# A change to a kernel

A Trainium2 kernel in raw Bass. Each change is traced through the code before it is run; then its result is given, and at the end why.

## The inputs

From the reference program:

~~~python
D_MODEL = 1024
BATCH = 1
SEQ = 512
DEPTH = 1
DEC_BATCH = 8
DEC_SEQ = 1
PAST_LEN = 2048
PAGE_SIZE = 128
N_HEADS = 16
HEAD_DIM = 64
N_KV_HEADS = 4
GROUP = N_HEADS // N_KV_HEADS
WINDOW = 128
BLOCK = 128
ROPE_THETA = 500000.0
ROPE_DIM = HEAD_DIM // 4
Q_WIDTH = N_HEADS * HEAD_DIM
KV_WIDTH = N_KV_HEADS * HEAD_DIM
POOL_WINDOWS = (2, 4, 8, 16)
POOL_GROUPS = 4
POOL_WIDTH = D_MODEL // 2
POOL_GROUP_DIM = POOL_WIDTH // POOL_GROUPS
POOL_STATE = max(POOL_WINDOWS) - 1
N_MEM = 256
MEM_HEADS = 4
MEM_HEAD_DIM = 64
MEM_WIDTH = MEM_HEADS * MEM_HEAD_DIM
N_BRANCHES = 3
IN_SIZES = (Q_WIDTH, KV_WIDTH, KV_WIDTH, POOL_WIDTH, MEM_WIDTH, N_BRANCHES * D_MODEL)
IN_WIDTH = sum(IN_SIZES)
N_EXPERT_GROUPS = 4
EXPERTS_PER_GROUP = 4
N_EXPERTS = N_EXPERT_GROUPS * EXPERTS_PER_GROUP
TOP_K_INNER = 2
D_EXPERT = 512
ALPHA = (2.0 * DEPTH) ** 0.25
BETA = (8.0 * DEPTH) ** -0.25
LN_EPS = 1e-5
kernel_name = 'hybrid_swa_pool_memxattn_hmoe_step'
~~~

The reference program's inputs, by name, type and shape:

~~~text
x_prompt: float32 [1, 512, 1024]
x_sample: float32 [8, 1, 1024]
cache_win_k: float32 [1, 8, 128, 4, 64]
cache_win_v: float32 [1, 8, 128, 4, 64]
state_pool: float32 [1, 8, 15, 512]
cache_mem_k: float32 [1, 8, 256, 4, 64]
cache_mem_v: float32 [1, 8, 256, 4, 64]
mem_prompt: float32 [1, 256, 1024]
w_in: float32 [1, 1024, 5376]
sinks: float32 [1, 16]
w_pool_mix: float32 [1, 4, 128, 128]
pool_scale: float32 [1, 512]
w_mem_k: float32 [1, 1024, 256]
w_mem_v: float32 [1, 1024, 256]
w_branch_a: float32 [1, 1024, 1024]
w_branch_b: float32 [1, 512, 1024]
w_branch_c: float32 [1, 256, 1024]
w_out: float32 [1, 1024, 1024]
ln1_g: float32 [1, 1024]
ln1_b: float32 [1, 1024]
w_group: float32 [1, 1024, 4]
b_group: float32 [1, 4]
w_router: float32 [1, 1024, 4, 4]
b_router: float32 [1, 4, 4]
w_gate: float32 [1, 16, 1024, 512]
w_up: float32 [1, 16, 1024, 512]
w_down: float32 [1, 16, 512, 1024]
ln2_g: float32 [1, 1024]
ln2_b: float32 [1, 1024]
~~~

## The kernel

This version passes the check below. Parts that the changes do not touch are left out, as marked.

~~~python
from contextlib import ExitStack
import concourse.bass as bass
from concourse import mybir
F32 = mybir.dt.float32
F32R = mybir.dt.float32r
I32 = mybir.dt.int32
BF16 = mybir.dt.bfloat16
ALU = mybir.AluOpType
ACT = mybir.ActivationFunctionType
AX = mybir.AxisListType
P = 128
D = 1024
KD = D // P
# ... lines 14 to 16 left out
TT = 5
TR = T // TT
# ... lines 19 to 25 left out
NE = NG * EG
DE = 512
CAP = P
# ... lines 29 to 39 left out
C_ID, C_ROT, C_COS, C_SIN, C_MASK = 0, 128, 256, 776, 1296
C_POOL, C_UP, C_ONE, C_I4, C_I16, C_B1, C_TOK, C_BM, C_I8, C_END = (
    1552, 1616, 1720, 1848, 1852, 1868, 1884, 1889, 1897, 1905)
NCH = NE + NOVER
G_LT, G_BK, G_CH, G_ROW, G_END = 0, 256, 272, 272 + NCH + 1, 272 + NCH + 1 + CAP
Q_SINK, Q_SINKR, Q_PSC, Q_BIAS, Q_END = 0, 16, 17, 21, 41
def decoder_step(nc, a, o):
    ctx = ExitStack()
    with ctx:
        def sem(name):
            return ctx.enter_context(nc.semaphore(name))
        def at(name, offset, shape, dt=F32):
            return nc.alloc_sbuf_tensor_at(name, shape, dt, offset=offset)
        RING, X, Z, OAL = 16512, 74880, 109120, 142400
        OB, OC, ML, CON, PRM, VV, TAIL = 159040, 175680, 184000, 200640, 208320, 211200, 222464
        SL = MPW * 4
# ... lines 56 to 70 left out
        con = at("con", CON, [P, C_END])
# ... lines 72 to 91 left out
        stat = at("stat", TAIL + 512, [P, 2, 8, 4])
        nsink = at("nsink", TAIL + 768, [P, 17])
        kvrow = at("kvrow", TAIL + 1024, [P, 512])
# ... lines 95 to 100 left out
        srow = at("srow", TAIL + 3072, [P, 264])
        scol = at("scol", TAIL + 4160, [P, P + NS])
        pcol = at("pcol", TAIL + 4704, [P, P])
        pnew = at("pnew", TAIL + 5216, [P, P])
        sstat = at("sstat", TAIL + 5728, [P, 16])
        qsp = at("qsp", TAIL + 5792, [P, 2, 2, NS, GRP])
        cqp = at("cqp", TAIL + 6304, [P, 2, 2, NS])
        kns = at("kns", TAIL + 6432, [P, 2, NS])
        urow = at("urow", TAIL + 3072, [P, 512])
# ... lines 110 to 113 left out
        hall = at("hall", RING + 2 * SL, [TR, TT, D])
# ... lines 115 to 117 left out
        lnb = at("lnb", VV + 4096, [P, D])
        lstat = [at(f"lstat{s}", VV + 8192 + s * 128, [P, 32]) for s in range(2)]
        R0 = ML
        K0 = VV + 8448
        K1 = TAIL + 5120
        gb16 = at("gb16", TAIL, [2 * KD, P])
        wgb = at("wgb", K1, [P, 2, KD, 20])
        brow = at("brow", K1 + 1280, [P, 20])
        l1stat = [at(f"l1stat{t}", TAIL + t * 96, [P, 24]) for t in range(TT)]
# ... lines 127 to 133 stand in the diff
        rankc = at("rankc", K1 + 640, [TR, TT, NE])
        tokm = at("tokm", K1 + 1152, [TR, 2, TT])
        both = rt("both", 11, [TR, TT, NE], BF16)
        upperb, onesb = at("upperb", K0 + 1216, [TR, TR], BF16), at("onesb", K0 + 1440, [TR, TR], BF16)
        m1, m2, i1, i2 = (rt(n, 12 + k, [TR, TT]) for k, n in enumerate(("m1", "m2", "i1", "i2")))
        w12 = at("w12", K0, [TR, 2, TT])
        picked = at("picked", R0 + 18 * 320, [TR, 2, TT, NE])
        slotf = rt("slotf", 20, [TR, 2, TT])
        oc, excl, incl = (at(n, K1 + 960 + 64 * i, [TR, NE]) for i, n in enumerate(("oc", "excl", "incl")))
        tots = at("tots", K1 + 1216, [TR, NE])
        ltri = at("ltri", TAIL + 4096, [TR, NE, NE])
        ocl = at("ocl", K0 + 1216, [TR, NE, NE])
        ovf, ovi = at("ovf", K0 + 1216, [TR, 8, NE]), at("ovi", K1 + 1280, [TR, 8])
        rcon = at("rcon", R0 + 34 * 320, [P, G_END])
        chunkr = at("chunkr", R0 + 47 * 320, [TR, 2, TT, NE], F32R)
        chunkw = at("chunkw", R0 + 40 * 320, [TR, 2, TT, NE])
        rowhot = at("rowhot", TAIL, [TR, 2, TT, CAP], F32R)
        ove = at("ove", K0 + 128, [P, 16], I32)
        slots = at("slots", K0 + 192, [P, NCH], I32)
        dest = at("dest", K0 + 288, [P, NCH], I32)
        wslot = at("wslot", K0 + 384, [P, NCH])
        spare = at("spare", K0 + 480, [P, NCH])
# ... lines 156 to 163 left out
        bhot = at("bhot", B0, [TR, 2, TT, CAP], F32R)
# ... lines 165 to 175 left out
        xethi = at("xethi", E0 + 4096, [P, KD, P], F32R)
        xetlo = at("xetlo", E0 + 8192, [P, KD, P], F32R)
        xethi1 = at("xethi1", E0 + 22528, [P, KD, P], F32R)
        xetlo1 = at("xetlo1", TAIL, [P, KD, P], F32R)
# ... lines 180 to 184 left out
        yout = [at("yout0", E0 + 22528, [P, D]), at("yout1", TAIL, [P, D])]
# ... lines 186 to 188 left out
        pick = [at(f"pick{q}", CON + 4 * c, [P, TT, TR], F32R) for q, c in enumerate((C_COS, C_SIN))]
        hthi2 = at("hthi2", E0 + 4096, [P, 4, P], F32R)
        htlo2 = at("htlo2", E0 + 8192, [P, 4, P], F32R)
        iotar = at("iotar", TAIL + 6432, [P, TR])
        destf = at("destf", TAIL + 6848, [P, 2])
        fsum, fmean, fsq, fvar, froot, fadj, frstd, fshift = (
            at(f"fln{n}", TAIL + 4096 + 32 * n, [P, TT]) for n in range(8))
# ... lines 196 to 198 left out
        ps = ctx.enter_context(nc.psum_tensor("ps", [P, 8, 512], F32))
# ... lines 200 to 230 left out
        h_ps, h_sum, h_stat, h_root, h_fac, h_nrm, h_gain, h_done, h_last, h_sent = (sem(n) for n in (
            "h_ps", "h_sum", "h_stat", "h_root", "h_fac", "h_nrm", "h_gain", "h_done", "h_last", "h_sent"))
        ht_ps, ht_out, lg_ps, lg_out = sem("ht_ps"), sem("ht_out"), sem("lg_ps"), sem("lg_out")
        rc_in, rd, gd_ok, dist_ok, r_exp, both_ok, rank_ps, list_ok, over_ok = (sem(n) for n in (
            "rc_in", "rd", "gd_ok", "dist_ok", "r_exp", "both_ok", "rank_ps", "list_ok", "over_ok"))
        slot_ps, slot_ok, wslot_ok = sem("slot_ps"), sem("slot_ok"), sem("wslot_ok")
# ... lines 237 to 239 left out
        slc_ok, xet_ps, xet_hi, xet_lo = (sem(n) for n in ("slc_ok", "xet_ps", "xet_hi", "xet_lo"))
        xe_in, y_sent = [sem(f"xe_in{q}") for q in range(2)], sem("y_sent")
# ... lines 242 to 245 left out
        f_init, f_again, f_sum, f_sq, f_stat, f_root, f_fac, f_nrm, f_gain, f_done, f_last, f_sent = (sem(n) for n in (
            "f_init", "f_again", "f_sum", "f_sq", "f_stat", "f_root", "f_fac", "f_nrm", "f_gain", "f_done", "f_last",
# ... lines 248 to 273 left out
        def both_dims(src, n):
            return src.rearrange("p (a n) -> p a n", a=1).broadcast_to([TR, TT, n])
# ... lines 276 to 281 left out
        def _(sp):
# ... lines 283 to 287 left out
            def piece(n, src, width, first=False):
                if not first:
# ... lines 290 to 320 left out
            def half_cache(dst, src, q, arrived):
                for t in range(2):
                    sp.dma_start(dst[q][:, :, :].rearrange("p (b t) d -> p b t d", t=2)[:, :, t, :],
                                 src[:, 4 * q:4 * q + 4, t, :]).then_inc(arrived, 16)
# ... lines 325 to 356 left out
            sp.dma_start(lng[:, :], a["ln1_g"].broadcast_to([P, D])).then_inc(ln_in, 16)
            sp.dma_start(lnb[:, :], a["ln1_b"].broadcast_to([P, D])).then_inc(ln_in, 16)
# ... lines 359 to 365 left out
            def expert_piece(n, s, src, first=False):
                if not first:
                    sp.wait_ge(ehi_ok, n + 1 - ER)
                    sp.wait_ge(elo_ok, n + 1 - ER)
                sp.dma_start(eraw[s][:, :], src).then_inc(eraw_in[s], 16)
            wg = a["w_gate"].rearrange("e (p h k) n -> e h p (k n)", h=2, k=4)
            wu = a["w_up"].rearrange("e (p h k) n -> e h p (k n)", h=2, k=4)
            wd = a["w_down"].rearrange("e (p h k) n -> e h p (k n)", h=2, k=2)
            def of(w, e, h):
                return w[bass.ds(e, 1), h].rearrange("a p n -> (a p) n")
            for n in range(2):
                sp.wait_ge(hi_split, N_O + 3 + n)
                sp.wait_ge(lo_split, N_O + 3 + n)
                expert_piece(n, n, wg[0, n], True)
            sp.wait_ge(h_sum, TT + 1)
            sp.dma_start(rcon[:, :], a["route_consts"]).then_inc(rc_in, 16)
            expert_piece(2, 2, wu[0, 0], True)
            for n in range(2):
# ... lines 384 to 397 stand in the diff
                expert_piece(12 + n, n, wu[2, n])
            for n in range(2):
                expert_piece(14 + n, 2 + n, wd[1, n])
            def weights(e, odd):
                n = 6 * odd - 2
                for k, w in enumerate((wg, wg, wu, wu)):
                    expert_piece(6 * e - 2 + k, (n + k) % ER, of(w, e, k % 2))
                for k in range(2):
                    expert_piece(6 * e + 2 + k, (n + 4 + k) % ER, of(wd, e - 1, k))
# ... lines 407 to 410 left out
            for k in range(2):
                expert_piece(6 * NE - 2 + k, ER - 2 + k, wd[NE - 1, k])
            sp.wait_ge(xet_ps, NE)
# ... lines 414 to 416 left out
            def sums(t, arrived):
                sp.dma_start(res[t][:, :], f_dram[t * TR:t * TR + TR, :]).then_inc(arrived, 16)
            for t in range(TT):
                sums(t, eraw_in[t])
            sp.dma_start(lng[:, :], a["ln2_g"].broadcast_to([P, D])).then_inc(ln_in, 16)
            sp.dma_start(lnb[:, :], a["ln2_b"].broadcast_to([P, D])).then_inc(ln_in, 16)
            sp.wait_ge(over_ok, 1)
            n_over = sp.value_load(ove[0:1, 8:9], min_val=0, max_val=NOVER)
            with sp.If(n_over > 0):
                with sp.Fori(0, NOVER) as j:
                    e = sp.value_load(ove[0:1, bass.ts(j, 1)], min_val=0, max_val=NE - 1)
                    with sp.If(j < n_over):
                        for k, w in enumerate((wg, wg, wu, wu, wd, wd)):
# ... lines 430 to 444 left out
        def _(ac):
# ... lines 446 to 448 left out
            def split(n, s, width, arrived, first=False, out=None):
                ac.wait_ge(raw_in[s], arrived)
                if not first:
                    ac.wait_ge(piece_used, n - 1)
                ac.activation(whi[s][:, 0:width] if out is None else out, raw[s][:, 0:width], ACT.Copy)\
# ... lines 454 to 650 left out
            for t in range(TT):
# ... lines 652 to 658 left out
                ac.activation(hall[:, t, :], hall[:, t, :], ACT.Identity, bias=ls[:, 20:21], scale=ls[:, 18:19])\
                  .then_inc(h_nrm, 1)
            def esplit(n, s, arrived, first=False):
                ac.wait_ge(eraw_in[s], arrived)
                if not first:
                    ac.wait_ge(e_used, n - 2)
                ac.activation(ehi[s % 3][:, :], eraw[s][:, :], ACT.Copy).then_inc(ehi_ok, 1)
            def xet(c, hi=xethi):
                ac.wait_ge(xet_ps, c + 1)
                ac.activation(hi[:, :, :].rearrange("p (a k) c -> p a (k c)", a=2), ps[:, 4:6, :], ACT.Copy)\
                  .then_inc(xet_hi, 1)
# ... lines 670 to 675 left out
            def y_copy(c, q, ready, sent=None):
                ac.wait_ge(e_used, ready)
                if sent is not None:
# ... lines 679 to 688 left out
            def expert(i, odd, y=True, more=True):
                e = 2 * i + odd
                def piece(e, k):
                    esplit(6 * e + k, 6 * odd + k, 16 * i + 16)
                piece(e, 0)
                if y:
                    y_copy(e - 2, odd, 6 * e - 2, None if y == "first" else 16 * (e - 3))
# ... lines 696 to 700 left out
                if more:
                    xet(e + 1)
# ... lines 703 to 709 left out
            esplit(0, 0, 16, True)
            esplit(1, 1, 16, True)
            ac.wait_ge(gd_ok, 1)
            ac.activation(gd[:, :, :], gd[:, :, :], ACT.Exp).then_inc(r_exp, 1)
# ... lines 714 to 716 left out
            esplit(2, 2, 16, True)
            xet(0)
            esplit(3, 3, 16)
            gated(0, 2)
            xet(1, xethi1)
            esplit(4, 4, 16)
            esplit(5, 5, 16)
            expert(0, 1, False)
            ac.wait_ge(wslot_ok, 1)
            for odd in range(2):
                expert(1, odd, "first")
# ... lines 728 to 737 left out
            with ac.If(n_over > 0):
                ac.wait_ge(wslot_ok, 2)
                with ac.Fori(0, NOVER) as j:
                    with ac.If(j < n_over):
                        n, c = 6 * j + 6 * NE, j + NE
                        xet(c)
                        arrived = 16 * j + 16 * (NE // 2 + 1)
                        for k in range(4):
                            esplit(n + k, 6 + k, arrived)
                        gated(c, n + 2)
                        for k in range(4, 6):
                            esplit(n + k, 6 + k, arrived)
# ... lines 750 to 780 left out
        def _(pe):
# ... lines 782 to 793 left out
            def product(outs, parts, start=True, stop=True, first=False):
                for n, out in enumerate(outs):
                    for k, (sh, sl, mh, ml) in enumerate(parts):
                        if first and n == 0:
# ... lines 798 to 811 left out
            def z_piece(n, s, first=False):
                pe.wait_ge(lo_split, n + 1)
                for u in range(2):
                    if not first:
                        pe.wait_ge(z_out, 2 * n + u - 1)
                    last = product(tokens(u), [(cols(whi[s], 8 * u + k), cols(wlo[s], 8 * u + k), xk(xhi, k), xk(xlo, k))
                                               for k in range(KD)], first=first and u == 0)
# ... lines 819 to 897 left out
            PRODUCTS = ((None, None, KD),) * 3 + ((oahi, oalo, 8), (obhi, oblo, 4), (ochi, oclo, 2))
            def block_of(n):
                return (A, n) if n < MT // 2 else (B, n - MT // 2)
            def merge(i, products=range(6), first=False):
                for u in products:
                    hi, lo, nk = PRODUCTS[u]
# ... lines 904 to 906 left out
                    if first:
# ... lines 908 to 927 left out
                    for half in range(2):
                        for k in range(nk):
# ... lines 930 to 934 left out
                            else:
                                mh, ml = by_half(hi[:, k, :])[half], by_half(lo[:, k, :])[half]
# ... lines 937 to 992 left out
            def sample(i):
# ... lines 994 to 1015 left out
                if i == S_PV:
                    pe.wait_ge(sw_act, 3)
                    pe.wait_ge(winv_in, 16)
                    for p in range(2):
                        out = ps[:, 7, 3 * P + 64 * p:3 * P + 64 * p + 64]
                        pe.matmul(out, v[0:NS, NB, p * P:p * P + P], pnew[0:NS, 64 * p:64 * p + 64],
                                  start=p == 0, stop=False, skip_group_check=True)
                if S_PV <= i <= S_OUT:
                    for p in range(2):
                        out = ps[:, 7, 3 * P + 64 * p:3 * P + 64 * p + 64].rearrange("q (a b j) -> q a b j", a=2, b=NS)
                        prob = pcol[:, 64 * p:64 * p + 64].rearrange("q (a b j) -> q a b j", a=2, b=NS)
                        for b in range(2 * (i - S_PV), 2 * (i - S_PV) + 2):
                            last = pe.matmul(out[:, :, b, :], cach_v[:, b, p * P:p * P + P], prob[:, :, b, :],
                                             start=False, stop=b == NS - 1, skip_group_check=True)
# ... lines 1030 to 1160 left out
            def turn(t, half=None):
                if half is None:
# ... lines 1163 to 1167 left out
                for k in range(KD) if half is None else range(4 * half, 4 * half + 4):
                    last = pe.transpose(ps[:, 4 + k // 4, (k % 4) * TR:(k % 4) * TR + TR],
                                        hall[:, t, k * P:k * P + P], ident[0:TR, 0:TR])
# ... lines 1171 to 1189 left out
            halves_of_last()
            turn(TT - 1, 1)
            logits(TT - 1)
            pe.wait_ge(both_ok, 1)
            flat = both[:, :, :].rearrange("p t n -> p (t n)")
            pe.matmul(ps[0:TR, 7, 0:TT * NE], upperb[:, :], flat, start=True, stop=False, skip_group_check=True)
            for u in range(TT):
                last = pe.matmul(ps[0:TR, 7, (u + 1) * NE:(TT + 1) * NE].rearrange("p (t n) -> p t n", n=NE),
# ... lines 1198 to 1227 stand in the diff
                        pe.matmul(ps[:, bank, :], hi[:, k, :], ehi[s[j]][:, w], start=k == 0, stop=False)
                        pe.matmul(ps[:, bank, :], lo[:, k, :], ehi[s[j]][:, w], start=False, stop=False)
                        last = pe.matmul(ps[:, bank, :], hi[:, k, :], elo[s[j]][:, w], start=False, stop=k == KD - 1)
                    last.then_inc(e_used, 1)
            def hidt(c, first=False):
                pe.wait_ge(hid_ok, c + 1)
                if not first:
                    pe.wait_ge(hidt_hi, c)
# ... lines 1236 to 1240 left out
            def down(c, n, s, first=False, taken=None, bank=2, hi=hthi, lo=htlo, between=None):
                pe.wait_ge(hidt_hi, c + 1)
                pe.wait_ge(hidt_lo, c + 1)
                if not first:
                    pe.wait_ge(y_out, c if taken is None else taken)
                for j in range(2):
                    pe.wait_ge(elo_ok, n + j + 1)
                    for q in range(2):
                        f = 2 * j + q
                        for h in range(2):
                            w = slice(q * D + h * 512, q * D + h * 512 + 512)
                            pe.matmul(ps[:, bank + h, :], hi[:, f, :], ehi[s[j]][:, w], start=f == 0, stop=False)
                            pe.matmul(ps[:, bank + h, :], lo[:, f, :], ehi[s[j]][:, w], start=False, stop=False)
                            last = pe.matmul(ps[:, bank + h, :], hi[:, f, :], elo[s[j]][:, w], start=False, stop=f == 3)
                    last.then_inc(e_used, 1)
                    if j == 0 and between is not None:
                        hidt(between)
            def expert(i, odd, first=False, more=True, hi=xethi, lo=xetlo):
                e = 2 * i + odd
                pe.wait_ge(xet_hi, e + 1)
                pe.wait_ge(xet_lo, e + 1)
                wide(6 * e - 2, (1, 2), 0, free=(act_ok, e), hi=hi, lo=lo)
# ... lines 1263 to 1276 stand in the diff
                expert(i, 1)
            expert(NE // 2 - 1, 0)
            expert(NE // 2 - 1, 1, more=False)
            pe.wait_ge(act_ok, NE)
            pe.wait_ge(hid_ok, NE)
            down(NE - 1, 6 * NE - 2, (1, 2), taken=ADDED, bank=0, hi=hthi2, lo=htlo2)
            pe.wait_ge(over_ok, 1)
            n_over = pe.value_load(ove[0:1, 8:9], min_val=0, max_val=NOVER)
# ... lines 1285 to 1291 stand in the diff
                for n in range(2 * TT):
                    last = pe.matmul(ps[:, 7, 2 * P:2 * P + NOVER], bhot[:, n // TT, n % TT, :].bitcast(F32),
                                     bonw[:, n // TT, n % TT, :], start=n == 0, stop=n == 2 * TT - 1)
                last.then_inc(slot_ps, 1)
                pe.wait_ge(y_hi, 3)
                pe.wait_ge(y_lo, 3)
                with pe.Fori(0, NOVER) as j:
                    with pe.If(j < n_over):
                        n, c = 6 * j + 6 * NE, j + NE
                        xet(c, 0, 16 * j + 16 * (NE // 2) + 16)
                        pe.wait_ge(xet_hi, c + 1)
                        pe.wait_ge(xet_lo, c + 1)
                        wide(n, (0, 1), 0, free=(act_ok, c))
                        wide(n + 2, (2, 0), 1, free=(hid_ok, c))
# ... lines 1306 to 1333 left out
        def _(ve):
            ve.wait_ge(xt_hi, 1)
            ve.tensor_tensor(xlo[:, 0:KD * T].rearrange("p (k t) -> p k t", k=KD)[:, :, SEQ:T],
                             ps[:, 3, 0:KD * NS].rearrange("p (k t) -> p k t", k=KD),
                             xhi[:, 0:KD * T].rearrange("p (k t) -> p k t", k=KD)[:, :, SEQ:T].bitcast(F32),
                             ALU.subtract).then_inc(xt_lo, 1)
            def split(n, s, width, first=False, out=None, hi=None):
                ve.wait_ge(hi_split, n + 1)
                if not first:
                    ve.wait_ge(piece_used, n - 1)
                ve.tensor_tensor(wlo[s][:, 0:width] if out is None else out, raw[s][:, 0:width],
                                 (whi[s][:, 0:width] if hi is None else hi).bitcast(F32), ALU.subtract)\
                  .then_inc(lo_split, 1)
            for k in range(KD):
# ... lines 1348 to 1350 left out
                ve.tensor_tensor(xlo[:, k * T:k * T + SEQ], ps[:, 4 + k % 4, :], xhi[:, k * T:k * T + SEQ].bitcast(F32),
                                 ALU.subtract).then_inc(xt_lo, 1)
# ... lines 1353 to 1359 left out
            for k in range(4):
                ve.wait_ge(mix_hi, k + 1)
                ve.scalar_tensor_tensor(halves(oblo[:, k, :]), pair(k % 2), prm[:, Q_PSC + k:Q_PSC + k + 1],
                                        halves(obhi[:, k, :].bitcast(F32)), ALU.mult, ALU.subtract).then_inc(mix_lo, 1)
                if k % 2:
                    for m in range(k - 1, k + 1):
                        ve.wait_ge(xt_hi, KD + 2 + m)
                        ve.tensor_tensor(mtlo[:, 2 * m:2 * m + 2, :], ps[:, 4 + m, :].rearrange("p (k m) -> p k m", k=2),
                                         mthi[:, 2 * m:2 * m + 2, :].bitcast(F32), ALU.subtract).then_inc(xt_lo, 1)
# ... lines 1369 to 1387 left out
            def scaled(g):
# ... lines 1389 to 1392 left out
                if kind == "swa":
                    w = P if b == 0 else 2 * P
                    mask = con[:, C_MASK + 2 * P - w:C_MASK + 2 * P].rearrange("p (a w) -> p a w", a=1)
                    ve.scalar_tensor_tensor(probs[s][:, :, 0:w], src[:, :, 0:w], SCALE, mask.broadcast_to([P, GRP, w]),
# ... lines 1397 to 1423 left out
            def rest(g):
                kind, b, h = groups[g]
                ve.wait_ge(o_hi, g + 1)
                if kind == "swa":
                    r, p = 64 * (h % 2), h // 2
                    dst = (slice(r, r + 64), slice(4 * p, 4 * p + 4), slice(b * P, b * P + P))
                    ve.tensor_tensor(oalo[dst], ps[r:r + 64, 6, :].rearrange("p (j q) -> p j q", j=4),
                                     oahi[dst].bitcast(F32), ALU.subtract).then_inc(o_lo, 1)
# ... lines 1432 to 1435 left out
            def quadrants(dst, src, head):
                for r in range(2):
                    rows = slice(64 * r, 64 * r + 64)
                    last = ve.tensor_tensor(dst[rows], src[rows, r], head[rows].bitcast(F32), ALU.subtract)
# ... lines 1440 to 1493 left out
            def half_split(j, half):
# ... lines 1495 to 1497 left out
                last = ve.tensor_tensor(wlo[n % 2][:, c], raw[n % 2][:, c], whi[n % 2][:, c].bitcast(F32), ALU.subtract)
# ... lines 1499 to 1537 left out
            def wo_split(j):
                n = N_O + j
                split(n, n % 2, PW, True, out=wolo[:, 2 * j:2 * j + 2, :].rearrange("p k n -> p (k n)"),
                      hi=wohi[:, 2 * j:2 * j + 2, :].rearrange("p k n -> p (k n)"))
            def merge(i, more, first=False):
                if more:
                    split(2 * i + N_G + 2, N_G % 2, MPW)
                if not first:
# ... lines 1546 to 1564 left out
                ve.tensor_tensor(mlo[:, bass.ds(i, 1), :].rearrange("p a c -> p (a c)"), mval[:, :],
                                 mhi[:, bass.ds(i, 1), :].rearrange("p a c -> p (a c)").bitcast(F32),
                                 ALU.subtract).then_inc(m_lo, 1)
            merge(0, True, True)
            ve.wait_ge(fold_ps, 1)
            for n in range(2):
                ve.tensor_tensor(wgb[:, n, :, :], wrt[:, :, :],
                                 ps[:, 7, KD * n:KD * n + KD].rearrange("p (k a) -> p k a", a=1).broadcast_to([P, KD, 20]),
# ... lines 1573 to 1579 left out
            ve.scalar_tensor_tensor(wrt[:, :, :], ps[:, 7, 64:84].rearrange("p (a n) -> p a n", a=1).broadcast_to([P, KD, 20]),
# ... lines 1581 to 1603 left out
            def link(ins):
                count[0] += 1
                ins.then_inc(rd, 1)
                ve.wait_ge(rd, count[0])
# ... lines 1608 to 1614 left out
            def summed(t, cols):
                ve.scalar_tensor_tensor(hall[:, t, cols], xrow[t % 2][:, cols], ALPHA,
# ... lines 1617 to 1620 left out
            for t in range(TT - 1):
# ... lines 1622 to 1630 left out
                spread(hall[:, t, :], l1stat[t][0:TR], h_stat, 4 * t)
# ... lines 1632 to 1635 left out
            x, ls = hall[:, t, :], l1stat[t][0:TR]
# ... lines 1637 to 1650 left out
            ve.wait_ge(h_root, t + 1)
            for n in range(4):
                factor(n, ls, h_fac, 4 * t)
            logit(TT - 1)
            ve.wait_ge(rd, count[0])
            def esplit(n, s, first=False):
                ve.wait_ge(ehi_ok, n + 1)
                if not first:
# ... lines 1659 to 1664 stand in the diff
            link(ve.tensor_reduce(gm[:, :], lg[:, :, 0:4], AX.X, ALU.max))
            ve.tensor_tensor(gd[:, :, :], lg[:, :, 0:4], over(gm, 4), ALU.subtract).then_inc(gd_ok, 1)
            link(ve.tensor_tensor(gk[:, :, :], lg[:, :, 0:4], over(gm, 4), ALU.is_lt))
            link(ve.scalar_tensor_tensor(gk[:, :, :], gk[:, :, :], 100.0, i4, ALU.mult, ALU.add))
            link(ve.tensor_reduce(gi[:, :], gk[:, :, :], AX.X, ALU.min))
            link(ve.tensor_tensor(gk[:, :, :], i4, over(gi, 4), ALU.not_equal))
            link(ve.scalar_tensor_tensor(em[:, :, :].rearrange("p t (g e) -> p t g e", g=4),
                                         gk[:, :, :].rearrange("p t (g a) -> p t g a", a=1).broadcast_to([TR, TT, 4, 4]),
                                         NEG, lg[:, :, 4:20].rearrange("p t (g e) -> p t g e", g=4), ALU.mult, ALU.add))
            def best(value, index, onehot):
                link(ve.tensor_reduce(value[:, :], em[:, :, :], AX.X, ALU.max))
                link(ve.tensor_tensor(cd[:, :, :], em[:, :, :], over(value, NE), ALU.is_lt))
                link(ve.scalar_tensor_tensor(cd[:, :, :], cd[:, :, :], 100.0, i16, ALU.mult, ALU.add))
                link(ve.tensor_reduce(index[:, :], cd[:, :, :], AX.X, ALU.min))
                link(ve.tensor_tensor(onehot, i16, over(index, NE), ALU.is_equal))
            best(m1, i1, picks[:, 0])
            link(ve.scalar_tensor_tensor(em[:, :, :], picks[:, 0], NEG, em[:, :, :], ALU.mult, ALU.add))
            best(m2, i2, picks[:, 1])
            ve.tensor_tensor(both[:, :, :], picks[:, 0], picks[:, 1], ALU.add).then_inc(both_ok, 1)
# ... lines 1684 to 1691 stand in the diff
                return x.rearrange("p (c t n) -> p c t n", c=1, t=1).broadcast_to([TR, c, TT, n])
# ... lines 1693 to 1715 stand in the diff
            ve.scalar_tensor_tensor(dest[:, 0:NE], found, float(T), spare[:, 0:NE], ALU.add, ALU.add).then_inc(slot_ok, 1)
            ve.wait_ge(r_exp, 2)
            link(ve.tensor_reduce(gs[:, :], gd[:, :, :], AX.X, ALU.add))
            link(ve.tensor_scalar(m1[:, :], m2[:, :], 1.0, ALPHA, ALU.add, ALU.mult))
            link(ve.tensor_tensor(m1[:, :], m1[:, :], gs[:, :], ALU.mult))
            link(ve.reciprocal(w12[:, 0, :], m1[:, :]))
# ... lines 1722 to 1734 stand in the diff
                    link(ve.scalar_tensor_tensor(oc[:, :], tots[:, :], float(CAP * m), oc[:, :], ALU.is_gt, ALU.add))
                link(ve.tensor_tensor(ocl[:, :, :], oc[:, :].rearrange("p (a e) -> p a e", a=1).broadcast_to([TR, NE, NE]),
                                      ltri[:, :, :], ALU.mult))
                link(ve.tensor_reduce(excl[:, :], ocl[:, :, :], AX.X, ALU.add))
                link(ve.tensor_tensor(incl[:, :], excl[:, :], oc[:, :], ALU.add))
                link(ve.tensor_tensor(ovf[:, :, :],
                                      con[0:TR, C_I8:C_I8 + 8].rearrange("p (j a) -> p j a", a=1).broadcast_to([TR, 8, NE]),
                                      incl[:, :].rearrange("p (a e) -> p a e", a=1).broadcast_to([TR, 8, NE]), ALU.is_ge))
# ... lines 1743 to 1745 left out
            def overflow_lists():
                for t in range(2):
                    ve.wait_ge(eraw_in[t], F_IN)
                link(ve.tensor_scalar(bchunk[:, :, :], rankc[:, :, :], float(CAP), None, ALU.is_ge))
                for m in range(2, TT):
                    link(ve.scalar_tensor_tensor(bchunk[:, :, :], rankc[:, :, :], float(CAP * m), bchunk[:, :, :], ALU.is_ge,
                                                 ALU.add))
                link(ve.scalar_tensor_tensor(brank[:, :, :], bchunk[:, :, :], float(-CAP), rankc[:, :, :], ALU.mult, ALU.add))
                link(ve.tensor_tensor(bpicked[:, :, :, :], picks[:, :, :, :], twice(brank), ALU.mult))
                link(ve.tensor_reduce(bplace[:, :, :], bpicked[:, :, :, :], AX.X, ALU.add))
                link(ve.tensor_tensor(bpick[:, :, :], bchunk[:, :, :],
                                      excl[:, :].rearrange("p (t n) -> p t n", t=1).broadcast_to([TR, TT, NE]), ALU.add))
# ... lines 1758 to 1761 left out
                link(ve.tensor_tensor(bon[:, :, :, :], along(con[0:TR, C_I8:C_I8 + NOVER], NOVER), wider(bidx[:, :, :], NOVER),
                                      ALU.is_equal))
                ve.tensor_tensor(bonr[:, :, :, :], bon[:, :, :, :], wider(tokm[:, :, :], NOVER), ALU.mult)
                ve.tensor_tensor(bonw[:, :, :, :], bon[:, :, :, :], wider(w12[:, :, :], NOVER), ALU.mult)
                ve.wait_ge(slot_ps, 3)
                ve.tensor_tensor(bhot[:, :, :, :], along(ps[0:TR, 7, 3 * P:4 * P], CAP), wider(bplace[:, :, :], CAP),
                                 ALU.is_equal).then_inc(list_ok, 1)
                ve.wait_ge(slot_ps, 4)
                found, cols = ps[:, 7, P:P + NOVER], slice(NE, NCH)
                ve.tensor_scalar(slots[:, cols], found, -1.0, float(T), ALU.min, ALU.add)
# ... lines 1772 to 1782 stand in the diff
                ve.tensor_tensor(act[:, :], ps[:, 0, :], sig[:, :], ALU.mult).then_inc(act_ok, 1)
            def hidden(c, ready, first=False):
                ve.wait_ge(e_used, ready)
                ve.wait_ge(act_ok, c + 1)
                if not first:
                    ve.wait_ge(hidt_ps, c)
                ve.tensor_tensor(hid[:, :], ps[:, 1, :], act[:, :], ALU.mult).then_inc(hid_ok, 1)
            def hidt(c):
                ve.wait_ge(hidt_hi, c + 1)
                ve.tensor_tensor(htlo[:, :, :].rearrange("p j c -> p (j c)"), ps[:, 6, :],
                                 hthi[:, :, :].rearrange("p j c -> p (j c)").bitcast(F32), ALU.subtract)\
                  .then_inc(hidt_lo, 1)
            def expert(i, odd, more=True):
                e = 2 * i + odd
                def piece(e, k):
                    esplit(6 * e + k, 6 * odd + k)
# ... lines 1799 to 1805 left out
                if more:
                    xet(e + 1)
                piece(e, 4)
                if not more:
                    ve.wait_ge(hidt_hi, e + 1)
                    ve.tensor_tensor(htlo2[:, :, :].rearrange("p j c -> p (j c)"), ps[:, 6, :],
                                     hthi2[:, :, :].rearrange("p j c -> p (j c)").bitcast(F32), ALU.subtract)\
                      .then_inc(hidt_lo, 1)
                piece(e, 5)
            def y_tail(q, halves):
                n = D // halves
                for h in range(halves):
                    ve.wait_ge(y_hi, q + h + 1)
# ... lines 1819 to 1825 stand in the diff
            esplit(4, 4)
            esplit(5, 5)
            hidden(0, 4, True)
            expert(0, 1)
            overflow_count()
            with ve.Fori(1, NE // 2 - 1) as i:
                expert(i, 0)
                expert(i, 1)
# ... lines 1834 to 1839 left out
            with ve.If(n_over > 0):
                overflow_lists()
                with ve.Fori(0, NOVER) as j:
                    with ve.If(j < n_over):
                        n, c = 6 * j + 6 * NE, j + NE
                        xet(c)
                        for k in range(4):
                            esplit(n + k, 6 + k)
                        silu(c)
                        for k in range(4, 6):
                            esplit(n + k, 6 + k)
# ... lines 1851 to 1890 left out
            def shifted(t):
                ve.wait_ge(f_gain, 4)
                ve.scalar_tensor_tensor(wide2(res[t]), pair_of(t), frstd[0:TR, t:t + 1], wide2(lnb), ALU.mult, ALU.add)\
# ... lines 1894 to 1920 left out
        def _(gp):
# ... lines 1922 to 1933 left out
            def link(ins):
                count[0] += 1
                ins.then_inc(pool_step, 1)
                gp.wait_ge(pool_step, count[0])
            link(gp.tensor_copy(pext[:, :, :, PST], z[:, ZU:ZU + 4, SEQ:T]))
            for g, w in enumerate(POOL_W):
# ... lines 1940 to 1953 left out
                gp.tensor_tensor(pooled[:, g, :], src[:, 0:T], z[:, ZU + g, :], ALU.subtract).then_inc(pooled_in, 1)
# ... lines 1955 to 1966 left out
            for g, (kind, b, h) in enumerate(groups):
                s, w = g % 2, P if kind == "swa" and b == 0 else 2 * P
                gp.wait_ge(sc_rec, g + 1)
                gp.tensor_tensor(probs[s][:, :, 0:w], probs[s][:, :, 0:w],
                                 stat[:, s, 6, :].rearrange("p (j w) -> p j w", w=1).broadcast_to([P, GRP, w]), ALU.mult)\
# ... lines 1972 to 1976 left out
            for t in range(TT):
                x = hall[:, t, :]
                if t < TT - 1:
                    gp.wait_ge(h_nrm, t + 1)
                    gp.tensor_tensor(x, x, lng[0:TR, :], ALU.mult).then_inc(h_gain, 1)
                    gp.wait_ge(h_gain, t + 1)
                    gp.tensor_tensor(x, x, lnb[0:TR, :], ALU.add).then_inc(h_done, 1)
                    gp.wait_ge(h_done, t + 1)
                else:
                    gp.wait_ge(h_last, 2)
                gp.dma_start(h_dram[t * TR:t * TR + TR, :], x).then_inc(h_sent, 16)
                gp.dma_start(f_dram[t * TR:t * TR + TR, :], x).then_inc(f_init, 16)
# ... lines 1989 to 2000 stand in the diff
                gp.sem_inc(slc_seen, 1)
            def scatter(c):
                if c:
                    gp.wait_ge(y_sent, 16 * c)
                else:
                    gp.wait_ge(slot_ok, 2)
                    gp.wait_ge(f_init, 16 * TT)
                gp.wait_ge(y_out, c + 1)
                send(dest[:, c:c + 1], c % 2)
# ... lines 2010 to 2016 stand in the diff
                    for q in range(2):
                        for t in range(TT):
                            last = gp.tensor_scalar(pick[q][:, t, :], iotar[:, :], float(TR * t), destf[:, q:q + 1],
                                                    ALU.add, ALU.is_equal)
                        last.then_inc(pick_ok, 1)
                if c >= 4:
                    scatter(c - 4)
# ... lines 2024 to 2027 left out
            with gp.If(n_over > 0):
                gp.wait_ge(slot_ok, 3)
                with gp.Fori(0, NOVER) as j:
                    with gp.If(j < n_over):
                        c = j + NE
                        gp.wait_ge(xe_in[0], 16 * j + 16 * (NE // 2))
                        gp.wait_ge(xet_ps, c)
# ... lines 2035 to 2038 left out
                        gp.indirect_dma_start(out=xe[0][:, :], out_offset=None, in_=h_dram,
                                              in_offset=bass.IndirectOffsetOnAxis(ap=slotc[:, :], axis=0))\
                          .then_inc(xe_in[0], 16)
# ... lines 2042 to 2051 left out
            gp.tensor_tensor(res[0][:, :], res[0][:, :], lnb[0:TR, :], ALU.add).then_inc(f_done, 1)
            for t in range(1, 3):
                gp.wait_ge(f_gain, 2 * t - 1)
                gp.tensor_tensor(res[t][:, :], res[t][:, :], lnb[0:TR, :], ALU.add).then_inc(f_done, 1)
def constants():
# ... lines 2057 to 2074 left out
    c[:, C_MASK:C_MASK + 2 * P] = np.where((k <= P + i) & (k >= i), 0.0, NEG)
# ... lines 2076 to 2082 left out
    c[:, C_B1:C_B1 + NE] = np.arange(NE) * CAP
# ... lines 2084 to 2087 left out
    g[:, G_LT:G_LT + NE * NE] = np.tril(np.ones((NE, NE)), -1).reshape(-1)
    g[:, G_BK:G_BK + NE] = (NE - 1 - np.arange(NE)) * CAP
    g[:, G_CH:G_CH + NCH + 1] = np.arange(NCH + 1) * CAP
    g[:, G_ROW:G_ROW + CAP] = np.arange(CAP)
    return c, g
def kernel(**inputs):
# ... lines 2094 to 2111 left out
    params = np.concatenate([
        np.broadcast_to(sinks, (P, NH)),
        sinks.reshape(NKV, 1, GRP).repeat(NS, 1).reshape(P, 1),
        x["pool_scale"][0].reshape(4, P).T,
        np.broadcast_to(np.concatenate([x["b_group"][0], x["b_router"][0].reshape(-1)]), (P, 20)),
    ], 1)
    w_route = np.concatenate([x["w_group"][0], x["w_router"][0].reshape(D, NE)], 1)
    data = {
        "consts": constants()[0],
        "route_consts": constants()[1],
        "params": params,
        "x_prompt": x["x_prompt"].reshape(SEQ, D),
        "x_sample": x["x_sample"].reshape(NS, D),
# ... lines 2125 to 2157 left out
~~~

## The check

Each version is built for the chip and then run in the instruction-level simulator with its race detector on. The run must end, and the outputs must be finite and agree with the reference within bounds. A version can fail by a data race, a semaphore race, a deadlock, NaN or inf, wrong values, a read of memory that it has not written, or a refusal by the build. The simulator fills memory that was never written with NaN and refuses most reads of bytes that still belong to an earlier tile.

## Change 1, to the kernel above

~~~diff
--- before.py
+++ after.py
@@ -127,7 +127,8 @@
         def rt(name, k, shape, dt=F32):
             return at(name, R0 + k * 320, shape, dt)
         lg = at("lg", TAIL + 512, [TR, TT, 20])
-        gm, gd, gs = rt("gm", 2, [TR, TT]), rt("gd", 3, [TR, TT, 4]), rt("gs", 4, [TR, TT])
+        gm, gd, gs = rt("gm", 2, [TR, TT]), rt("gd", 29, [TR, TT, 4]), rt("gs", 30, [TR, TT])
+        place0, hot0 = rt("place0", 31, [TR, TT]), rt("hot0", 21, [TR, TT, CAP])
         gi, gk = rt("gi", 5, [TR, TT]), rt("gk", 6, [TR, TT, 4])
         em, cd = rt("em", 7, [TR, TT, NE]), rt("cd", 8, [TR, TT, NE])
         picks = at("picks", K1, [TR, 2, TT, NE])
@@ -384,14 +385,14 @@
                 expert_piece(6 + n, 6 + n, wu[1, n], True)
             sp.wait_ge(h_done, TT - 1)
             sp.wait_ge(h_last, 2)
+            expert_piece(3, 3, wu[0, 1], True)
+            expert_piece(8, 8, wd[0, 0], True)
             sp.wait_ge(h_sent, 16 * TT)
-            expert_piece(3, 3, wu[0, 1], True)
-            sp.wait_ge(xe_in[0], 16)
             sp.wait_ge(f_init, 16 * TT)
+            sp.wait_ge(xet_ps, 1)
             for n in range(2):
                 expert_piece(4 + n, 4 + n, wg[1, n], True)
-            for n in range(2):
-                expert_piece(8 + n, 8 + n, wd[0, n], True)
+            expert_piece(9, 9, wd[0, 1], True)
             expert_piece(10, 10, wg[2, 0], True)
             expert_piece(11, 11, wg[2, 1], True)
             for n in range(2):
@@ -1198,30 +1199,42 @@
                                  onesb[:, :], both[:, u:u + 1, :].broadcast_to([TR, TT - u, NE]),
                                  start=False, stop=u == TT - 1, skip_group_check=True)
             last.then_inc(rank_ps, 1)
+            pe.wait_ge(list_ok, 1)
+            pe.wait_ge(h_done, TT - 1)
+            for t in range(TT):
+                if t == TT - 1:
+                    pe.wait_ge(h_last, 2)
+                for k in range(KD):
+                    last = pe.matmul(ps[:, 4 + k // 4, (k % 4) * P:(k % 4) * P + P],
+                                     hall[:, t, :].rearrange("p (c k) -> p k c", k=KD)[:, k, :], hot0[:, t, :],
+                                     start=t == 0 and k % 4 == 0, stop=t == TT - 1, skip_group_check=True)
+            last.then_inc(xet_ps, 1)
             for n in range(2 * TT):
                 if n % TT == 0:
-                    pe.wait_ge(list_ok, n // TT + 1)
+                    pe.wait_ge(list_ok, n // TT + 2)
                 last = pe.matmul(ps[:, 6, P:P + NE], rowhot[:, n // TT, n % TT, :], chunkr[:, n // TT, n % TT, :],
                                  start=n == 0, stop=n == 2 * TT - 1)
             last.then_inc(slot_ps, 1)
-            pe.wait_ge(list_ok, 3)
-            for n in range(2 * TT):
-                last = pe.matmul(ps[:, 7, P:P + NE], rowhot[:, n // TT, n % TT, :].bitcast(F32),
-                                 chunkw[:, n // TT, n % TT, :], start=n == 0, stop=n == 2 * TT - 1)
-            last.then_inc(slot_ps, 1)
-            def xet(c, q, arrived, first=False):
+            def weight_list():
+                pe.wait_ge(list_ok, 4)
+                for n in range(2 * TT):
+                    last = pe.matmul(ps[:, 7, P:P + NE], rowhot[:, n // TT, n % TT, :].bitcast(F32),
+                                     chunkw[:, n // TT, n % TT, :], start=n == 0, stop=n == 2 * TT - 1)
+                last.then_inc(slot_ps, 1)
+            def xet(c, q, arrived):
                 pe.wait_ge(xe_in[q], arrived)
-                if not first:
-                    pe.wait_ge(xet_hi, c)
-                    pe.wait_ge(xet_lo, c)
+                pe.wait_ge(xet_hi, c)
+                pe.wait_ge(xet_lo, c)
                 for k in range(KD):
                     last = pe.transpose(ps[:, 4 + k // 4, (k % 4) * P:(k % 4) * P + P],
                                         xe[q][:, :].rearrange("p (c k) -> p k c", k=KD)[:, k, :], ident)
                 last.then_inc(xet_ps, 1)
-            def wide(n, s, bank, first=False, free=None, hi=xethi, lo=xetlo):
+            def wide(n, s, bank, first=False, free=None, hi=xethi, lo=xetlo, between=None):
                 if free is not None:
                     pe.wait_ge(*free)
                 for j in range(2):
+                    if j and between is not None:
+                        between()
                     pe.wait_ge(elo_ok, n + j + 1)
                     for q in range(4):
                         k, w = 4 * j + q, slice(q * 512, q * 512 + 512)
@@ -1263,14 +1276,13 @@
                 hidt(e - 1, first)
                 wide(6 * e, (0, 1), 1, free=(hid_ok, e), hi=hi, lo=lo)
                 if more:
-                    xet(e + 1, 1 - odd, 16 * (i + odd) + 16)
+                    xet(e + 1, odd, 16 * i + 16)
                 down(e - 1, 6 * e + 2, (2, 0), first, between=None if more else e)
-            xet(0, 0, 16, True)
             pe.wait_ge(xet_hi, 1)
             pe.wait_ge(xet_lo, 1)
             wide(0, (0, 1), 0)
-            xet(1, 1, 16)
-            wide(2, (2, 0), 1)
+            weight_list()
+            wide(2, (2, 0), 1, between=lambda: xet(1, 0, 16))
             expert(0, 1, True, hi=xethi1, lo=xetlo1)
             with pe.Fori(1, NE // 2 - 1) as i:
                 expert(i, 0)
@@ -1285,7 +1297,7 @@
             with pe.If(n_over > 0):
                 pe.matmul(ps[:, 7, 3 * P:4 * P], con[:, C_ONE:C_ONE + P], pdiag[:, :], start=True, stop=True)\
                   .then_inc(slot_ps, 1)
-                pe.wait_ge(list_ok, 4)
+                pe.wait_ge(list_ok, 5)
                 for n in range(2 * TT):
                     pe.matmul(ps[:, 7, P:P + NOVER], bhot[:, n // TT, n % TT, :], bonr[:, n // TT, n % TT, :],
                               start=n == 0, stop=n == 2 * TT - 1)
@@ -1659,6 +1671,11 @@
                     ve.wait_ge(e_used, n - 2)
                 ve.tensor_tensor(elo[s % 3][:, :], eraw[s][:, :], ehi[s % 3][:, :].bitcast(F32), ALU.subtract)\
                   .then_inc(elo_ok, 1)
+            def xet(c, hi=xethi, lo=xetlo):
+                ve.wait_ge(xet_hi, c + 1)
+                ve.tensor_tensor(lo[:, :, :].rearrange("p (a k) c -> p a (k c)", a=2), ps[:, 4:6, :],
+                                 hi[:, :, :].rearrange("p (a k) c -> p a (k c)", a=2).bitcast(F32), ALU.subtract)\
+                  .then_inc(xet_lo, 1)
             def over(x, n):
                 return x[:, :].rearrange("p (t a) -> p t a", a=1).broadcast_to([TR, TT, n])
             i4, i16 = both_dims(con[0:TR, C_I4:C_I4 + 4], 4), both_dims(con[0:TR, C_I16:C_I16 + 16], 16)
@@ -1684,8 +1701,6 @@
             ve.wait_ge(ln_in, 32)
             ve.wait_ge(h_nrm, TT)
             ve.tensor_tensor(x, x, lng[0:TR, :], ALU.mult).then_inc(h_last, 1)
-            ve.wait_ge(h_last, 1)
-            ve.tensor_tensor(x, x, lnb[0:TR, :], ALU.add).then_inc(h_last, 1)
             def wider(x, n):
                 return x.rearrange("p c (t a) -> p c t a", a=1).broadcast_to([TR, x.shape[1], TT, n])
             def along(x, n, c=2):
@@ -1693,23 +1708,32 @@
             def twice(x):
                 return x[:, :, :].rearrange("p (a t) n -> p a t n", a=1).broadcast_to([TR, 2, TT, NE])
             ve.wait_ge(rank_ps, 1)
+            ve.wait_ge(rc_in, 16)
             rank = ps[0:TR, 7, 0:TT * NE].rearrange("p (t n) -> p t n", t=TT)
+            row = rcon[0:TR, G_ROW:G_ROW + CAP]
+            link(ve.scalar_tensor_tensor(place0[:, :], rank[:, :, 0], 1.0, both[:, :, 0], ALU.add, ALU.mult))
+            ve.scalar_tensor_tensor(hot0[:, :, :], row.rearrange("p (t n) -> p t n", t=1).broadcast_to([TR, TT, CAP]), 1.0,
+                                    place0[:, :].rearrange("p (t a) -> p t a", a=1).broadcast_to([TR, TT, CAP]),
+                                    ALU.add, ALU.is_equal).then_inc(list_ok, 1)
+            ve.wait_ge(h_last, 1)
+            ve.tensor_tensor(x, x, lnb[0:TR, :], ALU.add).then_inc(h_last, 1)
             total = ps[0:TR, 7, TT * NE:TT * NE + NE]
             link(ve.tensor_tensor(picked[:, :, :, :], picks[:, :, :, :],
                                   rank.rearrange("p (a t) n -> p a t n", a=1).broadcast_to([TR, 2, TT, NE]), ALU.mult))
             link(ve.tensor_reduce(slotf[:, :, :], picked[:, :, :, :], AX.X, ALU.add))
             ve.tensor_tensor(chunkr[:, :, :, :], picks[:, :, :, :], wider(tokm[:, :, :], NE), ALU.mult)
-            ve.wait_ge(rc_in, 16)
-            row = rcon[0:TR, G_ROW:G_ROW + CAP]
             for c in range(2):
                 ve.tensor_tensor(rowhot[:, c:c + 1, :, :], along(row, CAP, 1), wider(slotf[:, c:c + 1, :], CAP),
                                  ALU.is_equal).then_inc(list_ok, 1)
             ve.tensor_tensor(m2[:, :], m2[:, :], m1[:, :], ALU.subtract).then_inc(dist_ok, 1)
             link(ve.tensor_tensor(pdiag[:, :], ident, rcon[:, G_ROW:G_ROW + CAP], ALU.mult))
             link(ve.tensor_reduce(prow[:, :], pdiag[:, :], AX.X, ALU.add))
+            esplit(0, 0, True)
+            esplit(1, 1, True)
             ve.wait_ge(slot_ps, 1)
             found = ps[:, 6, P:P + NE]
             ve.tensor_scalar(slots[:, 0:NE], found, -1.0, float(T), ALU.min, ALU.add).then_inc(slot_ok, 1)
+            xet(0)
             link(ve.tensor_scalar(spare[:, 0:NE], found, 0.0, prow[:, 0:1], ALU.is_ge, ALU.mult))
             ve.scalar_tensor_tensor(destf[:, :], found[:, ADDED:NE], float(T), spare[:, ADDED:NE], ALU.add, ALU.add)
             ve.tensor_copy(iotar[:, :], rcon[:, G_ROW:G_ROW + TR])
@@ -1722,13 +1746,11 @@
             link(ve.tensor_tensor(w12[:, 1, :], m2[:, :], w12[:, 0, :], ALU.mult))
             link(ve.tensor_copy(rankc[:, :, :], rank))
             link(ve.tensor_copy(tots[:, :], total))
+            link(ve.tensor_copy(ltri[:, :, :], rcon[0:TR, G_LT:G_LT + NE * NE].rearrange("p (a e) -> p a e", a=NE)))
             ve.tensor_tensor(chunkw[:, :, :, :], picks[:, :, :, :], wider(w12[:, :, :], NE), ALU.mult).then_inc(list_ok, 1)
-            esplit(0, 0, True)
+            esplit(2, 2, True)
             ve.wait_ge(slot_ps, 2)
             ve.tensor_copy(wslot[:, 0:NE], ps[:, 7, P:P + NE]).then_inc(wslot_ok, 1)
-            link(ve.tensor_copy(ltri[:, :, :], rcon[0:TR, G_LT:G_LT + NE * NE].rearrange("p (a e) -> p a e", a=NE)))
-            esplit(1, 1, True)
-            esplit(2, 2, True)
             def overflow_count():
                 link(ve.tensor_scalar(oc[:, :], tots[:, :], float(CAP), None, ALU.is_gt))
                 for m in range(2, TT):
@@ -1772,11 +1794,6 @@
                 ve.tensor_copy(wslot[:, cols], ps[:, 7, 2 * P:2 * P + NOVER]).then_inc(wslot_ok, 1)
                 link(ve.tensor_scalar(spare[:, cols], found, 0.0, prow[:, 0:1], ALU.is_ge, ALU.mult))
                 ve.scalar_tensor_tensor(dest[:, cols], found, float(T), spare[:, cols], ALU.add, ALU.add).then_inc(slot_ok, 1)
-            def xet(c, hi=xethi, lo=xetlo):
-                ve.wait_ge(xet_hi, c + 1)
-                ve.tensor_tensor(lo[:, :, :].rearrange("p (a k) c -> p a (k c)", a=2), ps[:, 4:6, :],
-                                 hi[:, :, :].rearrange("p (a k) c -> p a (k c)", a=2).bitcast(F32), ALU.subtract)\
-                  .then_inc(xet_lo, 1)
             def silu(c):
                 ve.wait_ge(sig_ok, c + 1)
                 ve.wait_ge(hid_ok, c)
@@ -1819,7 +1836,6 @@
                     src = ps[:, (2, 0)[q]:(2, 0)[q] + 2, :].rearrange("p a n -> p (a n)")[:, h * n:h * n + n]
                     ve.scalar_tensor_tensor(ylo[q][:, h * n:h * n + n], src, wslot[:, ADDED + q:ADDED + q + 1],
                                             yhi[q][:, h * n:h * n + n].bitcast(F32), ALU.mult, ALU.subtract).then_inc(y_lo, 1)
-            xet(0)
             esplit(3, 3)
             silu(0)
             xet(1, xethi1, xetlo1)
@@ -1989,12 +2005,14 @@
             gp.wait_ge(slot_ok, 1)
             gp.wait_ge(h_sent, 16 * TT)
             def gather(c):
-                q = c % 2
-                if c >= 2:
-                    gp.wait_ge(xe_in[q], 16 * (c // 2))
+                q = 1 - c % 2
+                if c >= 3:
+                    gp.wait_ge(xe_in[q], 16 * ((c - 1) // 2))
                     gp.wait_ge(xet_ps, c - 1)
-                if c == 1:
+                if c == 2:
                     gp.wait_ge(xe_in[0], 16)
+                    gp.wait_ge(xet_ps, 1)
+                    gp.wait_ge(f_init, 16 * TT)
                 gp.indirect_dma_start(out=xe[q][:, :], out_offset=None, in_=h_dram,
                                       in_offset=bass.IndirectOffsetOnAxis(ap=slots[:, c:c + 1], axis=0))\
                   .then_inc(xe_in[q], 16)
@@ -2010,7 +2028,7 @@
             def send(rows, q):
                 gp.indirect_dma_start(out=f_dram, out_offset=bass.IndirectOffsetOnAxis(ap=rows, axis=0),
                                       in_=yout[q][:, :], in_offset=None, compute_op=ALU.add).then_inc(y_sent, 16)
-            for c in range(NE):
+            for c in range(1, NE):
                 gather(c)
                 if c == 2:
                     gp.wait_ge(slot_ok, 2)
~~~

### Trace

1. The diff, hunk by hunk.
- Names: `gd` moves from slot 3 to 29 and `gs` from 4 to 30. `place0` is new at slot 31, and `hot0` [104,5,128] at slot 21.
- SP: pieces 3 and 8 go ahead of `h_sent`. Pieces 4, 5 and 9 follow `xet_ps` 1, and the `xe_in[0]` wait goes.
- PE: expert 0's transposed tokens now come from `hall` times `hot0` into banks 4 and 5. The `list_ok` thresholds rise by one. `weight_list` becomes a function called after `wide(0)`, and `xet` loses `first`.
- PE `expert`: queue index `odd`, count `16 * i + 16`. `xet(1, 0, 16)` runs between the halves of `wide(2)`.
- PE overflow: `list_ok` 5.
- DVE: `xet` is defined earlier. The `lnb` add comes after `hot0`, `esplit(0)` and `esplit(1)` come before `slot_ps` 1, `xet(0)` follows `slots`, and the `ltri` copy moves ahead of `chunkw`. `esplit(2)` precedes `slot_ps` 2.
- Pool: gathers start at c = 1, with `q = 1 - c % 2`.

2. Space for the new names. With T = 520, TR is 104. `hot0` takes 5*128*4 = 2560 bytes per partition, exactly 8 slots of 320, so slots 21 to 28. `slotf` (slot 20) uses 40 bytes. `gd` at 29 uses 80 bytes, `gs` at 30 and `place0` at 31 use 20 each. `rcon` starts at slot 34. Among the printed `rt` names nothing collides. The base of the E0 buffers is left out, so their overlap with these slots cannot be checked.

3. Is `hot0` the right one-hot? `place0` = (rank+1)*both, and `hot0` = (row+1 == place0). A token not choosing expert 0 has 0, and row+1 is at least 1, so it never matches. A chosen token matches row == rank. `link` completes `place0` before it is read. Both matmul operands are F32 in SBUF and the output is [128,128] in banks 4 and 5.

4. Accumulation in banks 4 and 5. `start` holds at t = 0 with k = 0 and k = 4, the first matmul in each bank. The PSUM page of the Trainium skill says that such a matmul clears the bits of the whole bank over the quadrants it writes. Here that is all 128 partitions, so k = 1..3 at t = 0 overwrite and t = 1..4 add. The result is the sum over five tiles, as needed.

5. `hall` readiness. PE waits `h_done` 4 for tiles 0..3 and `h_last` 2 for tile 4. DVE raises `h_last` to 2 right after `list_ok` 1, needing nothing from PE in between. No cycle arises.

6. `list_ok` counts: `hot0` 1, `rowhot` c=0 2, c=1 3, `chunkw` 4, `bhot` 5. PE waits 1, then `n // TT + 2` = 2 and 3, then 4, then 5. They agree.

7. Does DVE stall at `xet(0)`? It needs `xet_hi` 1. ACT runs `esplit(0)`, `esplit(1)`, the Exp after `gd_ok`, `esplit(2, 2, 16, True)`, then `xet(0)` on `xet_ps` 1. None of the printed ones waits on a later DVE step; lines 714 to 716 are left out. PE then does `wide(0)` with `elo_ok` 1 and 2, both already issued by DVE. `weight_list` waits for `chunkw`, which follows `xet(0)`. `wide(2)` needs `elo_ok` 3, from `esplit(2)`, issued before DVE waits on `slot_ps` 2. The chain moves.

8. Gather queues. c=1 goes to xe[0], c=2 to xe[1], c=3 to xe[0], c=15 to xe[0]. PE: `xet(1, 0, 16)`; e=1 (i=0, odd=1) gives `xet(2, 1, 16)`; e=2 (i=1, odd=0) gives `xet(3, 0, 32)`, the second gather in xe[0]; e=14 gives `xet(15, 0, 128)`, the eighth. Gather 3 waits `xe_in[0]` 16 and `xet_ps` 2, so xe[0] has been read. In overflow, `16 * (NE // 2)` = 128 matches eight gathers. Counts hold.

9. SP pieces 3 and 8 before `h_sent`: do `eraw[3]` or `eraw[8]` lie over `hall`, which the DMAs and PE still read? The `eraw` addresses are left out, so this stays undecided. Pieces 4, 5 and 9 have `h_sent`, `f_init` and `xet_ps` 1.

10. The moved `ltri` copy. `rowhot = at("rowhot", TAIL, [TR, 2, TT, CAP], F32R)` takes 2*5*128*4 = 5120 bytes: TAIL to TAIL+5120. `ltri = at("ltri", TAIL + 4096, [TR, NE, NE])` takes 16*16*4 = 1024 bytes: TAIL+4096 to TAIL+5120. These are `rowhot` elements 1024 to 1279, meaning c=1, t=3 and c=1, t=4. Is `rowhot` dead when the copy runs?

11. Readers of `rowhot`: the slot matmuls, finished by `slot_ps` 1, which DVE has awaited; and `weight_list`, which reads `rowhot[:, n // TT, n % TT, :].bitcast(F32)` for n = 0..9 after `list_ok` 4. Before the change, the `ltri` copy stood after `ve.wait_ge(slot_ps, 2)`, hence after the weight matmuls. Now DVE order is `tots`, `link(ltri copy)`, `chunkw` with `list_ok` to 4, `esplit(2)`, then `slot_ps` 2. The copy completes under `link` before `list_ok` reaches 4. PE therefore reads the triangle on every schedule at n = 8 and n = 9.

12. Is that a race? The earlier read is ordered by `slot_ps` 1 and the later one by `link` plus `list_ok` 4. Every access is ordered, and the bytes are written and finite. It is neither a race nor an unwritten read.

13. Effect. At n = 8 the stationary columns hold `ltri` rows 0..7, at n = 9 rows 8..15: fixed zeros and ones, identical for every token. So ps[row, e] gains the sum of second-choice weights of up to 208 tokens at rows where the triangle is 1, while the real second-choice weight of each such token is lost unless its place happens to hold a 1. `wslot[:, 0:NE]` takes these figures and the printed tail code multiplies `y` by `wslot`. Expert outputs get scales far from the true ones.

14. Remaining reads of `rcon` after `esplit(0)` and `esplit(1)`: the `iotar` and `ltri` copies. Whether `elo[1]` overlays `rcon` is left out. `found` in bank 6 and rank in bank 7 are read before `weight_list` restarts bank 7, by `list_ok` 4.

15. Weighing. The semaphore chain, the gather parity and the new one-hot hold in what is printed. The `eraw` and `elo` placements are open but unseen. The clobber of the last 1024 bytes of `rowhot` ahead of `weight_list` is certain on every schedule. It should let the run end with finite outputs whose expert weights are wrong well beyond the bound.

Verdict before the run: it gives wrong values (chance of passing: 3 in 100).

### Result

The version read memory that it had not written, or went out of bounds.

~~~text
RuntimeError: Attempt to read data for sbuf tensor rowhot_163 (id: 120) accessed memory that's potentially conflicting with
  - ltri_156 (line 52, 
~~~

## Trying a fix

Steps 10 and 11 found it: the refused read of `rowhot_163` is `weight_list` at n = 8 and 9, and `ltri_156` is the triangle copied over TAIL+4096 to TAIL+5120. The message is cut after "line 52". The copy has to follow `slot_ps` 2.

~~~diff
--- before.py
+++ after.py
@@ -1747,9 +1747,9 @@
             link(ve.tensor_copy(rankc[:, :, :], rank))
             link(ve.tensor_copy(tots[:, :], total))
-            link(ve.tensor_copy(ltri[:, :, :], rcon[0:TR, G_LT:G_LT + NE * NE].rearrange("p (a e) -> p a e", a=NE)))
             ve.tensor_tensor(chunkw[:, :, :, :], picks[:, :, :, :], wider(w12[:, :, :], NE), ALU.mult).then_inc(list_ok, 1)
-            esplit(2, 2, True)
             ve.wait_ge(slot_ps, 2)
             ve.tensor_copy(wslot[:, 0:NE], ps[:, 7, P:P + NE]).then_inc(wslot_ok, 1)
+            link(ve.tensor_copy(ltri[:, :, :], rcon[0:TR, G_LT:G_LT + NE * NE].rearrange("p (a e) -> p a e", a=NE)))
+            esplit(2, 2, True)
             def overflow_count():
                 link(ve.tensor_scalar(oc[:, :], tots[:, :], float(CAP), None, ALU.is_gt))
~~~

`slot_ps` 2 now orders both matmul groups on `rowhot` before the copy. `esplit(2)` moves behind it, so `rcon` is still read before `elo[2]` is written, whose place is left out. No cycle arises: `wide(0)` and `weight_list` need only `elo_ok` 2, `xet_lo` 1 and `list_ok` 4, all raised earlier, and `wide(2)` gets `elo_ok` 3 afterwards. Counts are unchanged. The unseen `eraw` and `elo` placements could still hide a second fault. Chance of passing: 80 in 100.

The patched version passed the check.

The pass confirms that ordering the copy after the weight matmuls removes the refusal; the version was not run on a chip. It cures the fault, but gives up two reorderings: the early copy and `esplit(2, 2, True)` ahead of `slot_ps` 2. Moving `esplit(2, 2, True)` behind the copy guards against an `elo[2]` that might lie over `rcon`; that placement is left out, and no run tested the need for the move. "Has to follow" is too strong: separate dead bytes for `ltri` would also do. "Need only" omits `xet_hi` 1, already implied by `xet_lo` 1.

## Why change 1 failed

The check's own rule decides the case: the simulator refuses most reads of bytes that still belong to an earlier tile. Before the change, `ve.wait_ge(slot_ps, 2)` stood ahead of the copy and held it until the weight matmuls were done. A chip would be harmed too (not run): by the code, those matmuls would take the triangle as one-hot rows, and `wslot` would be wrong.

The trace in hindsight. Steps 10 and 11 reached the real pair and the right order. Step 12 is right that every access is ordered, but it fails where it serves to rule out a refusal: "It is neither a race nor an unwritten read." It asked whether the accesses were ordered and the bytes written and finite. It left out the other half of the rule stated with the check: the simulator "refuses most reads of bytes that still belong to an earlier tile". Two `at(...)` names lay over the same bytes, which were written through one and read through the other. The run therefore stopped at the read, before any output could be compared.

Steps 13 and 15 describe what the arithmetic would give if the read were allowed. By the code that would be so on a chip (not run), and it does not arise under this checker. The forecast in step 15 that the run would end with finite outputs was therefore false, and so was the verdict of wrong values. The other counts checked stand: 2560 bytes for `hot0`, 128 for the `xe_in[0]` wait of token group 15, and 5 for the overflow wait on `list_ok`. The patched version left all three as they were and passed.

To carry over. When a write is moved ahead of a wait, find which tensors share its bytes and whether any is still read later under its own name, before those bytes are written again through that name. If one is, expect this simulator in most cases to refuse the read before wrong values can reach an output.
